# A change to a kernel

A Trainium2 kernel in raw Bass. Each change is traced through the code before it is run; then its result is given, and at the end why.

## The inputs

From the reference program:

~~~python
D_MODEL = 1024
BATCH = 1
SEQ = 256
DEPTH = 2
DEC_BATCH = 1
DEC_SEQ = 64
PAST_LEN = 512
CHUNK = 64
QBLOCK = 128
HEAD_DIM = 64
GROUP_WIDTH = D_MODEL // 4
N_GH = GROUP_WIDTH // HEAD_DIM
RMS_EPS = 1e-6
ROPE_THETA = 10000.0
LRU_WIDTH = GROUP_WIDTH
LRU_BLOCKS = N_GH
LRU_BLOCK = LRU_WIDTH // LRU_BLOCKS
CONV_W = 4
LRU_C = 8.0
MLA_HEADS = N_GH
MLA_Q_RANK = GROUP_WIDTH
MLA_KV_RANK = GROUP_WIDTH // 2
MLA_NOPE = HEAD_DIM
MLA_ROPE = HEAD_DIM // 2
MLA_V = HEAD_DIM
RET_HEADS = N_GH
RET_DK = HEAD_DIM
RET_DV = HEAD_DIM
MLSTM_HEADS = N_GH
MLSTM_DK = HEAD_DIM
MLSTM_DV = HEAD_DIM
FFN_HIDDEN = -(-8 * D_MODEL // (3 * 256)) * 256
IN_SIZES = (LRU_WIDTH, LRU_WIDTH,
            MLA_Q_RANK, MLA_KV_RANK, MLA_ROPE,
            RET_HEADS * RET_DK, RET_HEADS * RET_DK, RET_HEADS * RET_DV, RET_HEADS * RET_DV,
            MLSTM_HEADS * MLSTM_DK, MLSTM_HEADS * MLSTM_DK, MLSTM_HEADS * MLSTM_DV, MLSTM_HEADS * MLSTM_DV,
            2 * MLSTM_HEADS)
~~~

The reference program's inputs, by name, type and shape:

~~~text
x_prompt: float32 [1, 256, 1024]
x_sample: float32 [1, 64, 1024]
cache_mla_ckv: float32 [2, 1, 512, 128]
cache_mla_krope: float32 [2, 1, 512, 32]
state_lru_h: float32 [2, 1, 256]
state_lru_conv: float32 [2, 1, 3, 256]
state_ret: float32 [2, 1, 4, 64, 64]
state_mlstm_C: float32 [2, 1, 4, 64, 64]
state_mlstm_n: float32 [2, 1, 4, 64]
state_mlstm_m: float32 [2, 1, 4]
norm_mix: float32 [2, 1024]
w_in: float32 [2, 1024, 2984]
lru_conv_w: float32 [2, 4, 256]
lru_conv_b: float32 [2, 256]
lru_wa: float32 [2, 4, 64, 64]
lru_ba: float32 [2, 256]
lru_wx: float32 [2, 4, 64, 64]
lru_bx: float32 [2, 256]
lru_lambda: float32 [2, 256]
mla_q_norm: float32 [2, 256]
mla_wq_b: float32 [2, 256, 384]
mla_qn_norm: float32 [2, 64]
mla_qr_norm: float32 [2, 32]
mla_kv_norm: float32 [2, 128]
mla_kr_norm: float32 [2, 32]
mla_wkv_b: float32 [2, 128, 512]
mla_kn_norm: float32 [2, 64]
mlstm_b_if: float32 [2, 8]
out_norm: float32 [2, 1024]
w_out: float32 [2, 1024, 1024]
norm_ffn: float32 [2, 1024]
w_gu: float32 [2, 1024, 5632]
w_down: float32 [2, 2816, 1024]
~~~

## The kernel

This version passes the check below. Parts that the changes do not touch are left out, as marked.

~~~python
from contextlib import ExitStack
import numpy as np
import concourse.bass as bass
from concourse import mybir
ALU = mybir.AluOpType
ACT = mybir.ActivationFunctionType
AX = mybir.AxisListType
F32 = mybir.dt.float32
P = 128
D = 1024
KT = D // P
SEQ, DEC, PAST = 256, 64, 512
DEPTH = 2
T = SEQ + DEC
TP = 384
NT = TP // P
G = 256
# ... lines 18 to 23 left out
FT = FFN // P
CONV = 4
AW = SEQ + DEC + CONV - 1
AS = SEQ + CONV - 1
# ... lines 28 to 38 left out
C_RK, C_RV, C_RG = C_RQ + G, C_RQ + 2 * G, C_RQ + 3 * G
C_MQ = C_RQ + 4 * G
C_MK, C_MV, C_MO, C_IF = C_MQ + G, C_MQ + 2 * G, C_MQ + 3 * G, C_MQ + 4 * G
SLOT = KT * 256
SLOTS = 5
HT = T // 2
# ... lines 45 to 51 stand in the diff
MSLOTS = 3
SCORE_PARTS = ((0, 384), (448, 64))
WARM = 12
WIDE = DEC + 8
def constants():
    parts, at, n = [], {}, 0
# ... lines 58 to 68 left out
    pos = np.concatenate([np.arange(SEQ), PAST + np.arange(DEC), np.zeros(TP - T)]).astype(np.float32)
# ... lines 70 to 83 left out
    put("cross", np.concatenate([np.exp((np.arange(DEC)[None, :] + 1.0) * lg[row_head(p)][:, None])
# ... lines 85 to 101 left out
def layer_uses():
# ... lines 103 to 109 left out
    d("ql0", "ql1", "kvr")
# ... lines 111 to 136 left out
        else:
            u += [("ga0", (6,)), ("gx0_", (2,)), ("ga1", (3,)), ("gx1_", (7,)), ("rgc", (6,))]
        if h == H - 1:
            u += [("bo1", (7,))]
    u += [("rkt", (4, 5)), ("bm1", (6,))]
# ... lines 142 to 149 stand in the diff
    for q in range(NQ):
        u += [(f"ya{q}", (3 * (q % 2),)), (f"yb{q}", (3 * (q % 2) + 1,)), (f"yc{q}", (3 * (q % 2) + 2,))]
    return u
def weight_chunks():
    c = [("ql", "w_in", C_QL, 256), ("kvr", "w_in", C_KV, 168), ("mo", "w_in", C_MO, 256),
# ... lines 155 to 164 left out
LAST_USE = {"kvr": "kvr", "ql": "ql1", "mo": "moc", "mv": "mvc", "mq": "mqc", "mk": "mkc", "rq": "rq1",
            "rk": "rk1", "rg": "rgc", "rv": "rvc", "lx": "lx1", "lg": "lg1"}
LAST_USE.update({f"o{i}": f"p{i}c" if i in OUTS else f"o{2 * i + 1}" for i in range(4)})
LAST_USE.update({f"f{j}": f"fc{j}" if j else "fb0" for j in range(FT)})
LAST_USE.update({f"y{q}_2": f"yc{q}" for q in range(NQ)})
def build(nc, I, O):
    with ExitStack() as ctx:
# ... lines 172 to 178 left out
        ring = sb("ring", [P, SLOTS, SLOT])
# ... lines 180 to 186 left out
        hT = sb("hT", [P, KT, TP])
# ... lines 188 to 209 left out
        def view(base, n, **kw):
            assert base + n <= AR, (base, n)
            return arena[:, base:base + n]
        yout = hT[:, :, :].rearrange("p k n -> p (k n)").rearrange("p (t n) -> p t n", t=NT)
# ... lines 214 to 217 left out
        p1c = view(FT * T + 7 * T, T).rearrange("p (j n) -> p j n", j=2)
# ... lines 219 to 270 left out
        ktm = part(NT, G)
# ... lines 272 to 308 left out
        hp4 = ktm[:, :, :].rearrange("p t n -> p (t n)")[:, 0:4 * HT].rearrange("p (k n) -> p k n", k=4)
# ... lines 310 to 335 left out
        r3 = sb("r3", [H, DEC + H])
# ... lines 337 to 339 left out
        glb = sb("glb", [P, H + 2 * DEC])
        ps = ctx.enter_context(nc.psum_tensor("ps", [P, 8, 512], F32))
        flat = ps[:, :, :].rearrange("p b n -> p (b n)")
# ... lines 343 to 345 left out
        banks = dict(uses)
# ... lines 347 to 352 left out
        before = {}
# ... lines 354 to 360 left out
        def wait_filled(eng, use, l):
            k = banks[use][0]
            eng.wait_ge(filled[k], l * nfill[k] + order[use])
        def claim(pe, use, l):
            for prev in before[use]:
                if prev is not None:
                    k = banks[prev][0]
                    pe.wait_ge(read[k], l * nfill[k] + order[prev])
                elif l > 0:
                    for k in {banks[last[b_]][0] for b_ in banks[use]}:
                        pe.wait_ge(read[k], l * nfill[k])
                else:
                    top = max(banks[use])
                    pe.wait_ge(sem("x_turned"), top + 1)
                    if 0 in banks[use]:
                        pe.wait_ge(sem("cols_ready"), 1)
        def bank(use, a, n, rows_=P):
            base = banks[use][0] * 512
            return flat[0:rows_, base + a:base + a + n]
        made = {}
        per = {}
        def need(eng, name, l, n, k=None):
            assert per.setdefault(name, n) == n, name
            eng.wait_ge(sem(name), l * n + (n if k is None else k))
        def stepper(eng, chain):
            def step(ins, name=None, bank_read=None):
                if bank_read is not None:
                    use, l = bank_read
                    k = banks[use][0]
                    ins.then_inc(read[k], 1)
                    eng.wait_ge(read[k], l * nfill[k] + order[use])
                    return
                k = name or chain
                made[k] = made.get(k, 0) + 1
                ins.then_inc(sem(k), 1)
                eng.wait_ge(sem(k), made[k])
            return step
        def now_read(eng, use):
            eng.sem_inc(read[banks[use][0]], 1)
# ... lines 400 to 402 left out
        def wait_bank_read(eng, use, l):
            k = banks[use][0]
# ... lines 405 to 436 left out
        for l in range(DEPTH):
# ... lines 438 to 445 left out
            for a in range(2):
                rs = slice(a * HD, (a + 1) * HD)
                SMALL.append((s0c[rs, l], s0v[a]))
                CIN.append((cin[rs, l, :, a, :], cv[a]))
                SMALL.append((ct[rs, l, a::2, HD], nv[a]))
                SMALL.append((wa[rs, l, :, rs], wav[a]))
                SMALL.append((wx[rs, l, :, rs], wxv[a]))
        NTABLES = 16 * (len(SMALL[5::2]) + 1)
        @block.sync
        def _(sp):
            for e in range(2):
                half = slice(e * D // 2, (e + 1) * D // 2)
                sp.dma_start(xtm[:, 1, half], I["x_prompt"][0, P:2 * P, half]).then_inc(sem(f"x_loaded{e}"), 16)
                sp.dma_start(xtm[0:DEC, 2, half], I["x_sample"][0, :, half]).then_inc(sem(f"x_loaded{e}"), 16)
# ... lines 460 to 467 left out
            for l in range(DEPTH):
# ... lines 469 to 472 left out
                for i, (name, which, c0, n) in enumerate(CHUNKS):
# ... lines 474 to 483 left out
                    if which == "w_gu":
# ... lines 485 to 487 left out
                    elif which == "w_down":
# ... lines 489 to 493 left out
                    elif name == "kvr":
# ... lines 495 to 498 left out
                    else:
                        src = w_in if which == "w_in" else w_out
# ... lines 501 to 505 left out
            for n, (a, e) in enumerate(((0, 512), (512, 768), (896, 1024), (768, 896))):
# ... lines 507 to 509 left out
                if n < 2:
                    sp.wait_ge(sem("y_out_s"), n + 1)
                    sp.dma_start(O["ys"][0, :, a:e], yout[0:DEC, 2, a:e]).then_inc(sem("y_written"), 16)
# ... lines 513 to 527 left out
        def _(pool):
            step = stepper(pool, "pool_chain")
            def pair_halves(l):
                need(pool, "normed", l, KT)
                wait_filled(pool, "ql1", l)
                h_at = lambda j, t: hT[:, j::2, t * HT:(t + 1) * HT]
# ... lines 534 to 542 left out
            def pair_weights(l, i):
# ... lines 544 to 548 left out
                elif i == 1:
                    wait_filled(pool, "kvr", l)
# ... lines 551 to 556 left out
                elif name == "rg":
# ... lines 558 to 560 left out
                    step(nc.gpsimd.tensor_tensor(hp4, hT[:, 1::2, 0:HT], hp[:, 2], ALU.subtract))
# ... lines 562 to 568 left out
            def out_weights(l, i):
                name = f"o{OUTS[i]}"
# ... lines 571 to 610 left out
            for l in range(DEPTH):
                if l == 0:
                    for n in range(2):
                        pool.wait_ge(sem("squared"), 2 * n + 2)
                        step(nc.gpsimd.tensor_tensor(hT[:, 2 * n, 0:T], hT[:, 2 * n, 0:T], hT[:, 2 * n + 1, 0:T], ALU.add),
# ... lines 616 to 635 left out
                out(O["s_ckv"][l, 0], ckvn[0:DEC, 2, :])
# ... lines 637 to 643 left out
                out(O["s_krope"][l, 0], krr[0:DEC, 2, :])
                out(O["p_mm"][l].rearrange("b h -> h b"), mro[:, SEQ - 1:SEQ])
                out(O["s_mm"][l].rearrange("b h -> h b"), mro[:, T - 1:T])
                need(pool, "q_ready", l, 1)
                both, first = slice(QD, QD + 2), slice(QD, QD + 1)
# ... lines 649 to 655 left out
                def rotate(n):
# ... lines 657 to 659 left out
                    for q in range(4):
                        to, of = slice(32 * q, 32 * q + 32), slice(32 * (q ^ 1), 32 * (q ^ 1) + 32)
# ... lines 662 to 664 left out
                    if n < 2:
                        for a in range(2):
                            rs = slice(a * HD, (a + 1) * HD)
                            step(nc.gpsimd.tensor_tensor(qh[rs, 2 * p + a, :], raws[n][rs], t2[rs], ALU.add),
# ... lines 669 to 671 left out
                for grp in "dc":
                    if grp == "c":
                        if l == 0:
                            pool.wait_ge(sem("tables_loaded"), NTABLES)
                        pair_weights(l, PAIRS.index("rg"))
# ... lines 677 to 680 left out
                    for h in range(H if grp == "d" else 2):
                        if grp == "d" and h == 0:
                            pair_weights(l, PAIRS.index("rv"))
# ... lines 684 to 692 left out
                for i in range(len(OUTS)):
                    out_weights(l, i)
                need(pool, "lru_x_in", l, 1)
                for s, (pre, e) in enumerate((("p", SEQ), ("s", 323))):
# ... lines 697 to 700 left out
                for s, (pre, e) in enumerate((("p", SEQ - 1), ("s", AW - 1))):
# ... lines 702 to 707 left out
                if l + 1 < DEPTH:
                    for p in OUTS:
# ... lines 710 to 713 left out
                if l + 1 < DEPTH:
                    wait_filled(pool, f"yc{NQ - 1}", l)
                    for t, val in ((qh[HD:P, 0::2, :], 0.0), (qh[0:HD, 1::2, :], 0.0), (kf[:, :, T:TP], 0.0),
                                   (wt[:, :, T:576], 0.0), (qg[:, :, DEC:P], 0.0), (vaug[:, :, :, HD:HD + 1], 1.0)):
# ... lines 718 to 720 left out
        def _(pe):
            mm = nc.tensor.matmul
            def fill(ins, use):
                ins.then_inc(filled[banks[use][0]], 1)
            pe.wait_ge(sem("set_up"), 1)
            for _ in range(WARM):
                mm(ps[:, 7, 0:P], dmx[:, 0:P], dmx[:, 0:P], start=True, stop=True)
# ... lines 728 to 738 left out
            for n, k in enumerate((0, 2, 4, 5, 6, 7)):
# ... lines 740 to 745 left out
                else:
                    need(pe, "squared", 0, 2 * KT, k + 1)
                ins = mm(bank("ms1", 0, T), C("ones"), hT[:, k, 0:T], start=(k == 0), stop=(k == KT - 1))
            fill(ins, "ms1")
            def norm_sum(use, l):
                claim(pe, use, l)
                for n, k in enumerate((0, KT - 2, KT - 1)):
                    if k >= KT - 2:
                        need(pe, "squared", l, 2 * KT, k + 1)
                    else:
                        pe.wait_ge(sem("sq_six"), l)
                    ins = mm(bank(use, 0, T), C("ones"), hT[:, k, 0:T], start=(n == 0), stop=(k == KT - 1))
                fill(ins, use)
            def feature(use, l, name, c, m, right=hT, ks=range(KT)):
# ... lines 760 to 763 left out
                for k in ks:
                    if right is not hT:
# ... lines 766 to 769 left out
                    ins = mm(bank(use, 0, T, m), w[:, k, c:c + m], right[:, k, 0:T], start=(k == 0), stop=(k == KT - 1))
                if ks[-1] == KT - 1:
                    fill(ins, use)
            def pair_product(name, l, p, opens=False, closes=False):
# ... lines 774 to 777 left out
                if opens:
                    claim(pe, use, l)
                if p in (3, 5, 6, 7):
                    need(pe, "mixed", l, MADE, PAIRS.index(name) + 1)
                for k in range(KT // 2):
                    left = {1: w[:, k, 0, 0, :], 2: w[:, k, 1, 0, :], 3: s4[:, k, :], 4: w[:, k, 1, 1, :],
                            5: w[:, k, 0, 1, :], 6: s2[:, k, :], 7: s3[:, k, :]}[p]
                    right = {1: hT[:, 2 * k, 0:HT], 2: hT[:, 2 * k + 1, 0:HT], 3: hT[:, 2 * k + 1, HT:T],
                             4: hp[:, 3, k, :] if name != "rg" else hp4[:, k, :],
                             5: hp[:, 0, k, :], 6: hp[:, 2, k, :], 7: hp[:, 1, k, :]}[p]
                    ins = mm(bank(use, at * HT, HT), left, right, start=(opens and k == 0), stop=(k == KT // 2 - 1),
                             skip_group_check=True)
                if closes:
                    fill(ins, use)
            def feature_pair(name, l):
                i = PAIRS.index(name)
# ... lines 794 to 796 left out
                def one(use, at, left, right, opens=False):
                    for k in range(KT // 2):
                        ins = mm(bank(use, at * HT, HT), left(k), right(k), start=(opens and k == 0),
                                 stop=(k == KT // 2 - 1), skip_group_check=True)
                    return ins
                def half(jj, t):
                    return lambda k: hT[:, 2 * k + jj, t * HT:(t + 1) * HT]
# ... lines 804 to 841 left out
            def value_tiles(which, l, p):
                u = f"{which}t{p}"
                claim(pe, u, l)
                need(pe, "pair_made", l, NPAIR, PAIRS.index(which) + 1)
                if which == "rv":
# ... lines 847 to 857 left out
            def pair_scores(grp, l, p):
                for a in range(2):
                    claim(pe, f"{grp}s{2 * p + a}", l)
                for c, k0, q0, n in ((0, 0, 0, 256), (256, 128, 128, 128), (448, 256, 256, 64)):
                    for a in range(2):
                        use, rs = f"{grp}s{2 * p + a}", slice(a * HD, (a + 1) * HD)
                        ins = mm(bank(use, c, n), kf[rs, p, k0:k0 + P], qh[rs, 2 * p + a, q0:q0 + n], start=True, stop=True)
                        if c == 448:
                            fill(ins, use)
            def head_out(use, l, h, wready, e, state, cross):
# ... lines 868 to 871 left out
                mm(o(0), w[:, 0:128], vaug[:, 0, h, 0:e], start=True, stop=True)
                mm(o(1), w[:, 128:256], vaug[:, 0, h, 0:e], start=True, stop=False)
                mm(o(1), w[:, 256:384], vaug[:, 1, h, 0:e], start=False, stop=True)
                mm(o(2), w[:, 448:576], vaug[:, 2, h, 0:e], start=True, stop=False)
                mm(o(2), cross, state, start=False, stop=True)
                for s, tiles in enumerate(((0, 1), (2,))):
                    for t in tiles:
                        a, b_ = vw[:, h % 2, t, 0:e], ktm[:, t, h * HD:(h + 1) * HD]
                        ins = mm(bank(use, 200 + 64 * s, 64, e), a, b_, start=(t == tiles[0]), stop=(t == tiles[-1]))
                fill(ins, use)
            def column_pair(use):
                def both(c, n, left, right, start, stop):
                    base = banks[use][0] * 512 + c
                    for a in range(2):
                        ins = mm(flat[a * HD:(a + 1) * HD, base:base + n], left(a), right(a), start=start, stop=stop,
                                 skip_group_check=True)
                    return ins
                return both
            def pair_out(p, l):
# ... lines 891 to 901 left out
                both(256, DEC, values(2), lambda a: wt[:, a, 448:512], False, False)
                both(256, DEC, lambda a: s0c[:, l, p, :], lambda a: qg[:, 2 * p + a, 0:DEC], False, True)
                for c, tiles in ((320, (0, 1)), (384, (2,))):
                    for t in tiles:
                        ins = both(c, HD, lambda a: ktm[:, t, (2 * p + a) * HD:(2 * p + a + 1) * HD],
                                   lambda a: vw[:, a, t, 0:HD], False, t == tiles[-1])
                fill(ins, use)
            def pair_mean(p, l):
                claim(pe, f"cm{p}", l)
                need(pe, "c_sq", l, 2, p + 1)
                fill(mm(bank(f"cm{p}", 0, T), C("headmean"), ysm[:, p, :], start=True, stop=True), f"cm{p}")
# ... lines 913 to 927 left out
            for l in range(DEPTH):
                def latents_out(tiles):
                    for i in tiles:
                        claim(pe, f"kv{i}", l)
                        lat = pastT[:, (i - 3) * P:(i - 2) * P] if i >= 3 else ckvT[:, i * P:(i + 1) * P]
                        fill(mm(bank(f"kv{i}", 0, 512), lat, wkvb[:, :], start=True, stop=True), f"kv{i}")
# ... lines 934 to 952 left out
                    need(pe, "past_T", l, 1)
                    latents_out(PAST_TILES[0:2])
                    pe.wait_ge(sem("cols_ready"), KT // 2 + 2)
                    latents_out(PAST_TILES[2:])
                need(pe, "normed", l, KT)
# ... lines 958 to 967 stand in the diff
                    wait_bank_read(pe, "ms1", l)
                    for ll in range(DEPTH):
                        for p in range(2):
                            ins = nc.tensor.transpose(ps[:, 3, (2 * ll + p) * P:(2 * ll + p + 1) * P],
                                                      cin[:, ll, p].rearrange("q a d -> q (a d)"), ident)
# ... lines 973 to 987 left out
                for t in range(NT):
                    ins = mm(bank("qms", t, 1), qls[:, 0, t * P:(t + 1) * P], C("ones")[:, 0:1], start=True, stop=True)
                fill(ins, "qms")
                for t in range(NT):
                    claim(pe, f"qt{t}", l)
                    for p in range(2):
                        ins = mm(bank(f"qt{t}", 0, H * QD), qlT[:, p, t * P:(t + 1) * P], wqb[:, p, :],
# ... lines 995 to 1015 left out
                mm(bank("gx", 0, H), C("ones", H), r3[:, DEC:DEC + H], start=True, stop=True)
                for p in range(2):
                    ins = mm(bank("gx", H + p * DEC, DEC), C("pairrow", H)[:, p * P:(p + 1) * P], r3[:, 0:DEC],
# ... lines 1019 to 1039 left out
                for h in range(H):
# ... lines 1041 to 1045 left out
                    else:
                        turn_keys(0, "k")
                        wait_chunk(pe, "rv", l)
                        pair_product("rv", l, 1, opens=True)
# ... lines 1050 to 1055 left out
                def between(h):
                    if h == 0:
                        pair_product("rv", l, 7, closes=True)
                        pair_product("rv", l, 3, opens=True)
                        pair_product("rv", l, 4, closes=True)
# ... lines 1061 to 1066 left out
                    else:
                        wait_chunk(pe, "rg", l)
                        pair_product("rg", l, 1, opens=True)
                        pair_product("rg", l, 2)
                        pair_product("rg", l, 6, closes=True)
                        pair_product("rg", l, 5, opens=True)
                        pair_product("rg", l, 7, closes=True)
                        head_mean(0)
                def chunk_scores(h):
# ... lines 1076 to 1080 left out
                    mm(bank(u, 0, 128), q[:, 0:128], k[:, 0:128], start=True, stop=True)
                    mm(bank(u, 128, 256), q[:, 128:256], k[:, 0:256], start=True, stop=True)
                    mm(bank(u, 448, 64), q[:, 256:384], k[:, 256:320], start=True, stop=True)
                    fill(mm(bank(u, 512, 512), q[:, 256:384], k[:, 384:896], start=True, stop=True), u)
# ... lines 1085 to 1092 left out
                def weigh_values(p):
# ... lines 1094 to 1100 left out
                    both(256, DEC, values(2), lambda a: pTs[a][:, 384:384 + DEC], False, False)
                    for i in range(4):
                        ins = both(256, DEC, values(3 + i), lambda a: pTs[a][:, 512 + i * P:512 + i * P + DEC], False, i == 3)
                    fill(ins, u)
                def head_mean(p):
# ... lines 1106 to 1108 left out
                    mm(bank(u, 0, T), C("headmean"), bsq[p], start=True, stop=False, skip_group_check=True)
                    for n in range(NT):
                        w_ = P if n < 2 else DEC
                        ins = mm(bank(u, n * P, w_), zsq[p][:, n, :], ident[:, 0:w_], start=False, stop=True,
                                 skip_group_check=True)
                    fill(ins, u)
                turn_keys(0, "q")
                pair_product("rv", l, 6, closes=True)
                pair_product("rv", l, 5, opens=True)
# ... lines 1118 to 1120 left out
                for h in range(H):
# ... lines 1122 to 1127 left out
                    else:
                        need(pe, "conv_done", l, 1)
                        for t in range(2):
                            for u, w in ((f"ga{t}", wa), (f"gx{t}_", wx)):
                                claim(pe, u, l)
                                fill(mm(bank(u, 0, AW), w[:, l, t, :], xc[:, t, :], start=True, stop=True), u)
                        pair_product("rg", l, 3, opens=True)
                        pair_product("rg", l, 4, closes=True)
# ... lines 1136 to 1143 left out
                def project(n, ks):
                    u = f"o{n}"
                    if ks[0] == 6:
                        claim(pe, u, l)
                    wait_chunk(pe, f"o{n // 2}", l)
                    w = chunk(f"o{n // 2}", l, 256)
                    for k in ks:
                        need(pe, f"mix{k // 2}", l, 1)
                        ins = mm(bank(u, 0, T), w[:, k, (n % 2) * P:(n % 2 + 1) * P], mixT[:, k, :],
                                 start=(k == 6), stop=(k == 1), skip_group_check=True)
                    if ks[-1] == 1:
                        fill(ins, u)
                feature("lg0", l, "lg", 0, P)
                head_mean(1)
                pair_out(0, l)
# ... lines 1159 to 1169 stand in the diff
                    i = OUTS.index(p)
                    use = f"p{p}" + {1: "a", 2: "a", 6: "a", 5: "b", 7: "b", 3: "c", 4: "c"}[which]
                    if opens:
                        claim(pe, use, l)
                    wait_chunk(pe, f"o{p}", l)
                    if which in (3, 5, 6, 7):
                        need(pe, "mixed", l, MADE, NPAIR + i + 1)
                    if which in (4, 5, 6, 7):
                        need(pe, "mix_sums", l, 4)
                    w, _ = quarters(f"o{p}", l)
                    at = {1: 0, 2: 2, 6: 1, 5: 0, 7: 1, 3: 0, 4: 1}[which]
                    for k in ks:
                        need(pe, f"mix{k}", l, 1)
                        left = {1: w[:, k, 0, 0, :], 2: w[:, k, 1, 0, :], 3: osum[i][2][:, k, :],
                                4: w[:, k, 1, 1, :], 5: w[:, k, 0, 1, :], 6: osum[i][0][:, k, :],
                                7: osum[i][1][:, k, :]}[which]
                        right = {1: mixT[:, 2 * k, 0:HT], 2: mixT[:, 2 * k + 1, 0:HT], 3: mixT[:, 2 * k + 1, HT:T],
                                 4: msum[3][:, k, :], 5: msum[0][:, k, :], 6: msum[2][:, k, :], 7: msum[1][:, k, :]}[which]
                        ins = mm(bank(use, at * HT, HT), left, right, start=(opens and k == ks[0]), stop=(k == 0),
                                 skip_group_check=True)
# ... lines 1190 to 1223 stand in the diff
                    if p in (3, 5, 6, 7):
                        need(pe, "mixed", l, MADE, NPAIR + len(OUTS) + i + 1)
                    for k in range(n):
                        left = {1: w[:, k, 0, 0, :], 2: w[:, k, 1, 0, :], 3: sums[:, i % MSLOTS, 2, k, :],
                                4: w[:, k, 1, 1, :], 5: w[:, k, 0, 1, :], 6: sums[:, i % MSLOTS, 0, k, :],
                                7: sums[:, i % MSLOTS, 1, k, :]}[p]
                        ins = mm(bank(use, at * HT, HT), left, right(k), start=(opens and k == 0 and at == 0),
                                 stop=(closes and k == n - 1), skip_group_check=True)
                    return ins
                def first_units():
                    claim(pe, "ms2", l)
                    claim(pe, "fa0", l)
                    claim(pe, "fb0", l)
                    wait_chunk(pe, "f0", l)
                    w = chunk("f0", l, 256)
                    def squares_sum(k, n):
# ... lines 1240 to 1246 stand in the diff
                    need(pe, "sq_seven", l, 1)
                    squares_sum(0, 0)
                    fill(squares_sum(KT - 1, 1), "ms2")
                    for k in range(5, KT):
                        ins = plain("fa0", 0, k)
# ... lines 1252 to 1255 left out
                def hidden_units(j):
                    wait_chunk(pe, f"f{j}", l)
                    fa, fb, fc = f"fa{j}", f"fb{j}", f"fc{j}"
                    def raw_h(jj, t):
                        def right(k):
                            if j == 1:
                                need(pe, "h_ready", l, 4, k + 1)
                            return hT[:, 2 * k + jj, t * HT:(t + 1) * HT]
                        return right
                    def h_sum(n, made_n):
                        def right(k):
                            if j == 1 and k == 0:
                                need(pe, "h_sums", l, 4, made_n)
                            return hT[:, 2 * k, HT:T] if n is None else h3[:, n, k, :]
# ... lines 1270 to 1290 left out
                def turn_y(t, ks, b_, at, ready):
                    w = P if t < 2 else DEC
                    need(pe, "x_new", DEPTH - 1, 2 * KT, KT + ready)
# ... lines 1294 to 1296 left out
                for q in range(NQ):
# ... lines 1298 to 1304 left out
                    for r in range(3):
                        i = FT - 1 + 3 * q + r
                        wait_chunk(pe, f"y{q}_{r}", l)
                        opens, closes = r == 0, r == 2
# ... lines 1309 to 1316 left out
                        product(ya, l, i, 1, raw_a(0, 0), opens, closes)
                        if not (l == DEPTH - 1 and q == NQ - 1):
                            product(ya, l, i, 2, raw_a(1, 0), opens, closes)
                        ins = product(ya, l, i, 6, a_sum(1), opens, closes)
                        if closes:
                            fill(ins, ya)
                        product(yb, l, i, 5, a_sum(0), opens, closes)
                        ins = product(yb, l, i, 7, a_sum(None), opens, closes)
                        if closes:
                            fill(ins, yb)
                        product(yc, l, i, 3, raw_a(1, 1), opens, closes)
                        ins = product(yc, l, i, 4, a_sum(2), opens, closes)
                        if closes:
# ... lines 1330 to 1342 left out
            def tail_product(r):
                w, n = quarters(f"y{NQ - 1}_{r}", DEPTH - 1)
                for k in range(n):
                    ins = mm(ps[:, 7, 0:HT], w[:, k, 1, 0, :], aT[:, 2 * (4 * r + k) + 1, 0:HT],
# ... lines 1347 to 1360 left out
        def _(act):
# ... lines 1362 to 1379 left out
                step(A(x, x, ACT.Exp, scale=-1.0), name)
            def squares(l, which, tiles=range(KT)):
                for k in tiles:
                    if which == 0 and l == 0:
                        act.wait_ge(sem("x_turned"), k + 1)
# ... lines 1385 to 1391 stand in the diff
            def mix_gains(l, tiles):
                for k in tiles:
                    A(xgm[:, k, :], xT[:, k, :], ACT.Copy, scale=col("norm_mix", l * KT + k)).then_inc(sem("mix_gained"), 1)
            def norm_stat(use, l):
                wait_filled(act, use, l)
# ... lines 1397 to 1401 left out
            for l in range(DEPTH):
                if l == 0:
                    squares(l, 0)
                if l > 0:
                    squares(l, 0, range(KT - 2, KT))
# ... lines 1407 to 1434 left out
                wait_bank_read(act, "kvr", l)
                for t in range(NT):
                    step(A(ktm[:, t, 0:KVR], ckvn[:, t, :], ACT.Square, accum_out=small[:, 8 + t:9 + t]))
                    step(A(ktm[:, t, KVR:KVR + ROPE], krn[:, t, :], ACT.Square, accum_out=small[:, 11 + t:12 + t]))
# ... lines 1439 to 1441 left out
                def pair_first(name):
                    i = PAIRS.index(name)
# ... lines 1444 to 1456 left out
                def value_copy(which, grp, p):
                    u = f"{which}t{p}"
# ... lines 1459 to 1480 left out
                for n in range(4):
                    rs = slice(n % 2 * HD, n % 2 * HD + HD)
                    step(A(qh[rs, n, :], raw[rs, n // 2, :], ACT.Copy), "mq_ready")
# ... lines 1484 to 1495 left out
                step(A(glb[:, :], bank("gx", 0, H + 2 * DEC), ACT.Exp), "glb")
                now_read(act, "gx")
                wait_filled(act, "mkt", l)
                step(A(ktm[:, :, :].rearrange("p t n -> p (t n)"), bank("mkt", 0, NT * G), ACT.Copy), "ktm_d")
# ... lines 1500 to 1537 left out
                def conv_input(k):
                    step(A(xpad[:, k, 259:262], cols[:, ROWS["conv0"] + l * 6 + k:ROWS["conv0"] + l * 6 + k + 5:2], ACT.Copy))
                    wait_filled(act, f"lx{k}", l)
                    step(A(xpad[:, k, 3:259], bank(f"lx{k}", 0, SEQ), ACT.Copy))
                    step(A(xpad[:, k, 262:326], bank(f"lx{k}", SEQ, DEC), ACT.Copy), "xpad")
                    now_read(act, f"lx{k}")
                def gelu_input(k):
                    wait_filled(act, f"lg{k}", l)
                    step(A(lg[:, k, 0:SEQ], bank(f"lg{k}", 0, SEQ), ACT.Copy))
                    step(A(lg[:, k, AS:AW], bank(f"lg{k}", SEQ, DEC), ACT.Copy), "lg")
# ... lines 1548 to 1590 left out
                step(A(ktm[:, :, :].rearrange("p t n -> p (t n)"), bank("rkt", 0, NT * G), ACT.Copy), "ktm_c")
# ... lines 1592 to 1613 left out
                need(act, "gelu_arg", l, 1)
                sigmoid(fl(gg), one_c[:, :], "gelu_sig")
                need(act, "lru_scanned", l, 1)
                step(A(fl(an), fl(ah), ACT.Square), "h_sq")
                pair_rstd(1)
# ... lines 1619 to 1630 stand in the diff
                def gate_silu(j):
                    need(act, "gate_in", l, FT, j + 1)
                    if j >= 2:
                        need(act, "gated", l, FT, j - 1)
                    step(A(ps[:, 6 + j % 2, 0:T], cb[:, j % 2, 0:T], ACT.Silu), "silu")
                for j in range(1, FT):
                    wait_filled(act, f"fa{j}", l)
                    step(A(p1c[:, j % 2, :], bank(f"fa{j}", 0, HT), ACT.Copy), "p1_copied")
# ... lines 1639 to 1641 left out
                for q in range(NQ):
                    if l == DEPTH - 1 and q == NQ - 1:
# ... lines 1644 to 1647 left out
                        step(A(yout[0:DEC, 2, 0:512], ps[0:DEC, 0, :], ACT.Copy), "y_out_s")
# ... lines 1649 to 1651 left out
                        step(A(yout[0:DEC, 2, 512:768], ps[0:DEC, 2, 0:256], ACT.Copy), "y_out_s")
# ... lines 1653 to 1655 left out
                    step(A(p1c[:, q % 2, :], bank(f"ya{q}", 0, HT), ACT.Copy), "p1_copied")
                    if q > 0 and l + 1 < DEPTH:
                        squares(l + 1, 0, range(2 * q - 2, 2 * q))
                        mix_gains(l + 1, range(2 * q - 2, 2 * q))
            act.wait_ge(sem("y_turned"), 7)
            step(A(yout[0:DEC, 2, 768:1024], ps[0:DEC, 0, 0:256], ACT.Copy), "y_out_s")
            act.wait_ge(sem("y_turned"), 9)
            step(A(yout[:, 0:2, 896:1024], ps[:, 1, 0:256].rearrange("p (t n) -> p t n", t=2), ACT.Copy), "y_out")
            act.dma_start(O["ys"][0, :, 768:1024], yout[0:DEC, 2, 768:1024]).then_inc(sem("y_written"), 16)
        @block.vector
        def _(dve):
# ... lines 1667 to 1671 left out
            step(v.memset(xtm[DEC:P, 2, :], 0.0), "x_cleared")
            step(v.memset(hT[:, :, T:TP], 0.0), "x_cleared")
            for t in (mift[:, :, :], kf[:, :, T:TP], wt[:, :, T:576], qg[:, :, DEC:P], r1[:, T:TP], nm[:, T:TP],
# ... lines 1675 to 1680 left out
            def normalise(l, gain):
                need(dve, "rstd", l, 2, 1)
                for k in range(KT):
                    step(v.scalar_tensor_tensor(out=hT[:, k, 0:T], in0=xT[:, k, :], scalar=col(gain, l * KT + k),
# ... lines 1685 to 1747 left out
            for l in range(DEPTH):
# ... lines 1749 to 1769 left out
                def half_sums():
                    h_at = lambda j, t: hT[:, j::2, t * HT:(t + 1) * HT]
# ... lines 1772 to 1775 left out
                def pair_result(name):
# ... lines 1777 to 1786 left out
                    need(dve, "p1_copied", l, P1S, PAIRS.index(name) + 1)
# ... lines 1788 to 1799 left out
                def scans():
                    one = C("ones", H)[:, 0:1]
                    for a, e, init in ((0, SEQ, 0.0), (SEQ, T, m0[:, l:l + 1])):
# ... lines 1803 to 1807 left out
                    step(v.tensor_scalar(r3[:, 0:DEC], r2[:, SEQ:T], m0[:, l:l + 1], None, ALU.add))
                    step(v.tensor_scalar(r3[:, DEC:DEC + H], ident[0:H, 0:H], r3[:, DEC - 1:DEC], None, ALU.mult))
# ... lines 1810 to 1822 left out
                query_latents(1)
                if l == 0:
                    lam_begin()
                    half_sums()
                    key_copies(PAST_TILES, 0)
# ... lines 1828 to 1833 stand in the diff
                step(v.tensor_copy(krn[:, :, :], kvr[:, :, KVR:160]), bank_read=("kvr", l))
                sc = ktm
                need(dve, "kvr_gif_done", l, 2, 1)
                if l == 0:
                    dve.wait_ge(sem("consts_loaded"), 16 * 5)
# ... lines 1839 to 1847 left out
                f_at = banks["mgt"][0]
# ... lines 1849 to 1901 left out
                for p in range(2):
                    step(v.tensor_tensor(qg[:, 2 * p:2 * p + 2, 0:DEC], qh[:, 2 * p:2 * p + 2, SEQ:T],
                                         glb[:, H + p * DEC:H + (p + 1) * DEC].unsqueeze(1).broadcast_to([P, 2, DEC]),
# ... lines 1905 to 1964 left out
                def carry_c():
                    need(dve, "rq_ready", l, 2)
                    cr = C("cross").rearrange("p (k n) -> p k n", k=2)
                    for p in range(2):
                        step(v.tensor_tensor(qg[:, 2 * p:2 * p + 2, 0:DEC], qh[:, 2 * p:2 * p + 2, SEQ:T],
                                             cr[:, p, :].unsqueeze(1).broadcast_to([P, 2, DEC]), ALU.mult),
# ... lines 1971 to 2038 left out
                def c_pair(p):
# ... lines 2040 to 2043 left out
                    step(v.scalar_tensor_tensor(out=sst[:, p, 1, :], in0=s0c[:, l, p, :],
                                                scalar=C("cross")[:, (p + 1) * DEC - 1:(p + 1) * DEC],
# ... lines 2046 to 2078 left out
                step(v.memset(ah[:, :, SEQ:AS], 0.0))
# ... lines 2080 to 2083 left out
                step(v.memset(lg[:, :, SEQ:AS], 0.0))
# ... lines 2085 to 2089 left out
                for k in range(2):
                    step(v.tensor_tensor_scan(ah[:, k, 0:SEQ], aa[:, k, 0:SEQ], ay[:, k, 0:SEQ], 0.0, ALU.mult, ALU.add))
# ... lines 2092 to 2100 left out
                for k in range(2):
                    need(dve, "a_rstd", l, 2, k + 1)
                    step(v.tensor_tensor(mixT[:, k, 0:SEQ], gg[:, k, 0:SEQ], aw[:, k, 0:SEQ], ALU.mult))
                    step(v.tensor_tensor(mixT[:, k, SEQ:T], gg[:, k, AS:AW], aw[:, k, AS:AW], ALU.mult),
                         "mix0" if k else None)
                m_at = lambda j, t: mixT[:, j::2, t * HT:(t + 1) * HT]
                step(v.tensor_tensor(msum[0], m_at(0, 1), m_at(0, 0), ALU.subtract), "mix_sums")
# ... lines 2108 to 2117 stand in the diff
                    mid = xT[:, 2 * p:2 * p + 2, :].rearrange("p k n -> p (k n)")[:, HT:3 * HT]
                    need(dve, "p1_copied", l, P1S, NPAIR + OUTS.index(p) + 1)
                    step(v.tensor_tensor(pair_u2, pair_p1, bank(a, HT, HT), ALU.add))
                    step(v.tensor_tensor(x11, x11, pair_p1, ALU.add))
                    step(v.tensor_tensor(x11, x11, bank(a, 2 * HT, HT), ALU.add), bank_read=(a, l))
                    wait_filled(dve, b_, l)
                    step(v.tensor_tensor(pair_u34.rearrange("p (t n) -> p t n", t=2),
                                         bank(b_, 0, T).rearrange("p (t n) -> p t n", t=2),
                                         pair_u2.unsqueeze(1).broadcast_to([P, 2, HT]), ALU.add))
                    step(v.tensor_tensor(x22, x22, pair_u34[:, HT:T], ALU.add))
                    step(v.tensor_tensor(x22, x22, bank(b_, 0, HT), ALU.add), bank_read=(b_, l))
                    step(v.tensor_tensor(mid, mid, pair_u34, ALU.add))
                    wait_filled(dve, c, l)
# ... lines 2131 to 2146 stand in the diff
                                         rstd[:, :].unsqueeze(1).broadcast_to([P, 2, T]), ALU.mult), "h_ready")
                dve.wait_ge(sem("a_out"), l + 1)
                now_made(dve, "arena_f")
                h_at = lambda j, t: hT[:, j::2, t * HT:(t + 1) * HT]
                step(v.tensor_tensor(h3[:, 0], h_at(0, 1), h_at(0, 0), ALU.subtract), "h_sums")
# ... lines 2152 to 2161 left out
                def gate_up(j):
                    fa, fb, fc = f"fa{j}", f"fb{j}", f"fc{j}"
                    c = cb[:, j % 2, :]
                    p1 = p1c[:, j % 2, :]
                    need(dve, "p1_copied", l, P1S, NPAIR + len(OUTS) + j)
# ... lines 2167 to 2195 left out
                for q in range(NQ):
                    ya, yb, yc = f"ya{q}", f"yb{q}", f"yc{q}"
                    p1 = p1c[:, q % 2, :]
                    x11, x22 = xT[:, 2 * q, 0:HT], xT[:, 2 * q + 1, HT:T]
                    mid = xT[:, 2 * q:2 * q + 2, :].rearrange("p k n -> p (k n)")[:, HT:3 * HT]
                    need(dve, "p1_copied", l, P1S, NPAIR + len(OUTS) + FT + q)
# ... lines 2202 to 2215 left out
                    if q > 0 and l + 1 < DEPTH:
                        need(dve, "squared", l + 1, 2 * KT, 2 * q)
                        for k in range(max(2 * q - 2, 1), 2 * q):
                            step(v.tensor_tensor(hT[:, 0, 0:T], hT[:, 0, 0:T], hT[:, k, 0:T], ALU.add),
                                 "sq_six" if k == KT - 3 else None)
                    wait_filled(dve, yc, l)
                    step(v.tensor_tensor(mid, mid, bank(yc, 0, T), ALU.add), "x_new")
                    now_read(dve, yc)
                    if tail:
                        dve.wait_ge(sem("tail_done"), 1)
                        step(v.tensor_tensor(x11, x11, ps[:, 7, 0:HT], ALU.add), "x_new")
                    else:
                        now_made(dve, "x_new")
# ... lines 2229 to 2238 left out
_STATES = [("ckv", lambda t: (t, KVR)), ("krope", lambda t: (t, ROPE)), ("lru_h", lambda t: (G,)),
           ("lru_conv", lambda t: (CONV - 1, G)), ("ret", lambda t: (H, HD, HD)),
           ("mC", lambda t: (H, HD, HD)), ("mn", lambda t: (H, HD)), ("mm", lambda t: (H,))]
_OUTS = [("yp", (1, SEQ, D)), ("ys", (1, DEC, D))]
_OUTS += [(f"{s}_{n}", (DEPTH, 1) + f(t)) for s, t in (("p", SEQ), ("s", DEC)) for n, f in _STATES]
# ... lines 2244 to 2249 left out
    arrays, ins, outs = {}, {}, {}
# ... lines 2251 to 2253 left out
        ins[name] = nc.dram_tensor(f"in_{name}", a.shape, _mybir.dt.from_np(a.dtype), kind="ExternalInput").ap()
# ... lines 2255 to 2262 left out
~~~

## The check

Each version is built for the chip and then run in the instruction-level simulator with its race detector on. The run must end, and the outputs must be finite and agree with the reference within bounds. A version can fail by a data race, a semaphore race, a deadlock, NaN or inf, wrong values, a read of memory that it has not written, or a refusal by the build. The simulator fills memory that was never written with NaN and refuses most reads of bytes that still belong to an earlier tile.

## Change 1, to the kernel above

~~~diff
--- before.py
+++ after.py
@@ -45,7 +45,8 @@
 NQ = KT // 2
 PAIRS = ("mo", "mv", "mq", "mk", "rv", "rg")
 NPAIR = len(PAIRS)
-OUTS = (2, 3)
+OUTS = (0, 1)
+NEW_ORDER = (4, 5, 0, 1, 2, 3, 6, 7)
 MIXES = FT - 1 + 3 * NQ
 MADE = NPAIR + len(OUTS) + MIXES
 P1S = NPAIR + len(OUTS) + FT - 1 + NQ
@@ -142,8 +143,8 @@
     u += [(f"cs{h}", (2 + h % 2,)) for h in range(H)]
     d("lg0", "lg1")
     u += [("cp0", (4,)), ("cm0", (2,)), ("cp1", (5,)), ("cm1", (7,)), ("am0", (6,)), ("am1", (7,))]
-    u += [(f"o{n}", (n,)) for n in range(4)]
-    u += [("p2a", (4,)), ("p2c", (5,)), ("p3a", (6,)), ("p3c", (7,)), ("p2b", (0,)), ("p3b", (1,))]
+    u += [(f"o{n}", (n - 4,)) for n in range(4, KT)]
+    u += [("p0a", (4,)), ("p0c", (5,)), ("p1a", (6,)), ("p1c", (7,)), ("p0b", (0,)), ("p1b", (1,))]
     u += [("ms2", (3,)), ("fa0", (0,)), ("fb0", (2,))]
     for j in range(1, FT):
         u += [(f"fa{j}", (3 * (j % 2),)), (f"fb{j}", (3 * (j % 2) + 1,)), (f"fc{j}", (3 * (j % 2) + 2,))]
@@ -958,10 +959,15 @@
                 claim(pe, "kvr", l)
                 wait_chunk(pe, "kvr", l)
                 w = chunk("kvr", l, 168)
-                for t in range(NT):
+                for t in range(NT - 1):
                     for k in range(KT):
-                        ins = mm(bank("kvr", t * 168, 168), hT[:, k, t * P:(t + 1) * P], w[:, k, :],
-                                 start=(k == 0), stop=(k == KT - 1))
+                        mm(bank("kvr", t * 168, 168), hT[:, k, t * P:(t + 1) * P], w[:, k, :],
+                           start=(k == 0), stop=(k == KT - 1))
+                base = banks["kvr"][0] * 512 + 2 * 168
+                for k in range(KT):
+                    rs = slice(k % 2 * DEC, k % 2 * DEC + DEC)
+                    ins = mm(flat[rs, base:base + 168], hT[:, k, SEQ:T], w[:, k, :], start=(k < 2), stop=(k >= KT - 2),
+                             skip_group_check=True)
                 fill(ins, "kvr")
                 if l == 0:
                     pe.wait_ge(sem("cin_loaded"), 16 * len(CIN))
@@ -1159,11 +1165,11 @@
                 pair_scores("c", l, 1)
                 feature("lg1", l, "lg", P, P)
                 pair_mean(0, l)
-                for n in range(3):
+                for n in range(4, 7):
                     project(n, (6, 7))
                 pair_out(1, l)
-                project(3, (6, 7))
-                for n in range(4):
+                project(7, (6, 7))
+                for n in range(4, KT):
                     project(n, (2, 3))
                 pair_mean(1, l)
                 def out_product(p, which, ks, opens=False, closes=False):
@@ -1190,34 +1196,36 @@
                     if closes:
                         fill(ins, use)
                 early, late, every = (3, 1), (2,), (3, 1, 2, 0)
-                out_product(2, 1, early, opens=True)
-                out_product(2, 2, early)
-                out_product(2, 3, early, opens=True)
+                out_product(0, 1, early, opens=True)
+                out_product(0, 2, early)
                 need(pe, "h_sq", l, 1)
                 for t in range(2):
                     claim(pe, f"am{t}", l)
                     fill(mm(bank(f"am{t}", 0, AW), C("headmean"), an[:, t, :], start=True, stop=True), f"am{t}")
-                for n in range(4):
+                for n in range(4, KT):
                     project(n, (4, 5))
-                for which in (1, 2, 3):
-                    out_product(2, which, late)
-                out_product(3, 1, early + late, opens=True)
-                out_product(3, 2, early + late)
-                for n in range(4):
+                for which in (1, 2):
+                    out_product(0, which, late)
+                out_product(1, 1, early + late, opens=True)
+                out_product(1, 2, early + late)
+                out_product(0, 3, early + late, opens=True)
+                for n in (4, 5):
                     project(n, (0, 1))
                 for which in (1, 2, 3):
-                    out_product(2, which, (0,))
+                    out_product(0, which, (0,))
                 for which in (1, 2):
-                    out_product(3, which, (0,))
-                out_product(2, 6, every, closes=True)
-                out_product(2, 5, every, opens=True)
-                out_product(2, 7, every, closes=True)
-                out_product(2, 4, every, closes=True)
-                out_product(3, 6, every, closes=True)
-                out_product(3, 5, every, opens=True)
-                out_product(3, 7, every, closes=True)
-                out_product(3, 3, every, opens=True)
-                out_product(3, 4, every, closes=True)
+                    out_product(1, which, (0,))
+                out_product(0, 6, every, closes=True)
+                out_product(0, 5, every, opens=True)
+                out_product(0, 7, every, closes=True)
+                out_product(0, 4, every, closes=True)
+                out_product(1, 6, every, closes=True)
+                out_product(1, 5, every, opens=True)
+                out_product(1, 7, every, closes=True)
+                out_product(1, 3, every, opens=True)
+                out_product(1, 4, every, closes=True)
+                for n in (6, 7):
+                    project(n, (0, 1))
                 def product(use, l, i, p, right, opens, closes):
                     w, n = quarters(MIX_CHUNKS[i], l)
                     at = {1: 0, 2: 2, 6: 1, 5: 0, 7: 1, 3: 0, 4: 1}[p]
@@ -1240,7 +1248,7 @@
                         need(pe, "squared", l, 2 * KT, KT + k + 1)
                         return mm(bank("ms2", 0, T), C("ones"), hT[:, k, 0:T], start=(n == 0), stop=(n == 1))
                     def plain(use, q, k):
-                        need(pe, "x_gained", l, KT, k + 1)
+                        need(pe, "x_gained", l, KT, NEW_ORDER.index(k) + 1)
                         return mm(bank(use, 0, T), w[:, k, q * P:(q + 1) * P], xg[:, k, :], start=(k == 0), stop=(k == KT - 1))
                     for k in range(5):
                         plain("fa0", 0, k)
@@ -1385,7 +1393,7 @@
                     elif which == 0:
                         need(act, "x_new", l - 1, 2 * KT, KT + k + 1)
                     else:
-                        need(act, "x_new", l, 2 * KT, k + 1)
+                        need(act, "x_new", l, 2 * KT, NEW_ORDER.index(k) + 1)
                     step(A(hT[:, k, 0:T], xT[:, k, :], ACT.Square), "squared")
                     if which == 1:
                         step(A(xg[:, k, :], xT[:, k, :], ACT.Copy, scale=col("norm_ffn", l * KT + k)), "x_gained")
@@ -1619,12 +1627,13 @@
                 for t in range(2):
                     wait_filled(act, f"am{t}", l)
                     rsqrt_(l, aw[:, t, :], bank(f"am{t}", 0, AW), 1, name="a_rstd", use=f"am{t}")
-                squares(l, 1, range(4))
+                squares(l, 1, (4, 5))
                 for p in OUTS:
-                    need(act, "x_new", l, 2 * KT, 2 * p)
+                    need(act, "x_new", l, 2 * KT, 2 * p + 2)
                     wait_filled(act, f"p{p}a", l)
                     step(A(pair_p1, bank(f"p{p}a", 0, HT), ACT.Copy), "p1_copied")
                     squares(l, 1, range(2 * p, 2 * p + 2))
+                squares(l, 1, (6, 7))
                 norm_stat("ms2", l)
                 act.preload_act_table_set("silu_and_others")
                 need(act, "arena_f", l, 1)
@@ -1828,6 +1837,10 @@
                 latent_sum()
                 wait_filled(dve, "kvr", l)
                 kvr = bank("kvr", 0, 504).rearrange("p (t n) -> p t n", t=NT)
+                other = ktm[0:DEC, 2, 0:168]
+                step(v.tensor_copy(other, kvr[DEC:P, 2, :]))
+                step(v.memset(kvr[DEC:P, 2, :], 0.0))
+                step(v.tensor_tensor(kvr[0:DEC, 2, :], kvr[0:DEC, 2, :], other, ALU.add))
                 step(v.tensor_copy(mift[:, :, :].rearrange("p t (g n) -> p t g n", g=2)[:, :, :, 0:H],
                                    kvr[:, :, 160:168].rearrange("p t (g n) -> p t g n", g=2)), "mif_copied")
                 step(v.tensor_copy(ckvn[:, :, :], kvr[:, :, 0:KVR]))
@@ -2108,10 +2121,10 @@
                 step(v.tensor_tensor(msum[2], m_at(1, 1), msum[0], ALU.subtract), "mix_sums")
                 step(v.tensor_tensor(msum[1], m_at(1, 1), m_at(0, 1), ALU.subtract), "mix_sums")
                 step(v.tensor_tensor(msum[3], m_at(1, 0), msum[2], ALU.subtract), "mix_sums")
-                def squares_so_far(n):
-                    need(dve, "squared", l, 2 * KT, KT + n)
-                    step(v.tensor_tensor(hT[:, 0, 0:T], hT[:, 0, 0:T], hT[:, n - 1, 0:T], ALU.add),
-                         "sq_seven" if n == KT - 1 else None)
+                def add_squares(k):
+                    need(dve, "squared", l, 2 * KT, KT + max(NEW_ORDER.index(k), NEW_ORDER.index(0)) + 1)
+                    step(v.tensor_tensor(hT[:, 0, 0:T], hT[:, 0, 0:T], hT[:, k, 0:T], ALU.add),
+                         "sq_seven" if k == 6 else None)
                 def out_pair(p):
                     a, b_, c = (f"p{p}{x}" for x in "abc")
                     x11, x22 = xT[:, 2 * p, 0:HT], xT[:, 2 * p + 1, HT:T]
@@ -2131,16 +2144,22 @@
                     step(v.tensor_tensor(mid, mid, bank(c, 0, T), ALU.add), "x_new")
                     now_read(dve, c)
                     now_made(dve, "x_new")
-                for n in range(4):
+                def out_unit(n):
                     wait_filled(dve, f"o{n}", l)
                     step(v.tensor_tensor(xT[:, n, :], xT[:, n, :], bank(f"o{n}", 0, T), ALU.add), "x_new")
                     now_read(dve, f"o{n}")
-                    if n > 1:
-                        squares_so_far(n)
-                for p in OUTS:
-                    squares_so_far(2 * p)
-                    out_pair(p)
-                    squares_so_far(2 * p + 1)
+                out_unit(4)
+                out_unit(5)
+                out_pair(0)
+                add_squares(4)
+                add_squares(5)
+                add_squares(1)
+                out_pair(1)
+                add_squares(2)
+                out_unit(6)
+                add_squares(3)
+                out_unit(7)
+                add_squares(6)
                 need(dve, "rstd", l, 2, 2)
                 for k in range(4):
                     step(v.tensor_tensor(hT[:, 2 * k:2 * k + 2, 0:T], xg[:, 2 * k:2 * k + 2, :],
~~~

### Trace

1. Hunks in order.
 - `OUTS` becomes `(0, 1)`; `NEW_ORDER` is added. `MADE` and `P1S` use only `len(OUTS)`.
 - `layer_uses`: o4..o7 take banks 0..3; p0a 4, p0c 5, p1a 6, p1c 7, p0b 0, p1b 1.
 - PE kvr: tile 2 is split by parity of k onto partitions 0:64 and 64:128.
 - PE `project` calls: n = 4..7, chunks o2 and o3.
 - PE out products: pairs 0 and 1, product 3 of pair 0 opened later, (0, 1) parts of units 6 and 7 last.
 - `plain` waits and ACT `squares` waits go through `NEW_ORDER`.
 - ACT: squares (4, 5), pairs, (6, 7).
 - DVE kvr: `other` in ktm, a PSUM memset, an add in PSUM.
 - DVE: `add_squares`, `out_unit`, new sequence.

2. kvr matmuls. Tile 2 occupies columns 336..503 of the bank. k=0 writes partitions 0:64 with start, k=1 writes 64:128 with start; k=2..5 add by parity; k=6 and 7 stop. Does the start at k=1 clear the bits of the k=0 half? The Trainium skill's PSUM page puts the zero region at the bank times the written quadrants, so k=1 clears quadrants 2 and 3 only. The starts also clear bits of tiles 0 and 1, but their groups are finished and clearing leaves data alone. Output starts at 0 and 64 are legal column tiles, and both have full K=128. `hT[:, k, SEQ:T]` gives 64 columns, matching 64 output rows. `fill(ins)` sits on k=7, and matmuls complete in order, so it covers all eight.

3. DVE merge. `wait_filled(dve, "kvr", l)` precedes it. The copy takes PSUM partitions 64:128 into SBUF partitions 0:64, 168 columns within the 256 of `ktm[:, 2]`. The memset writes fp32 to PSUM, 4-byte legal. The add has one PSUM input and one SBUF input, both starting at partition 0. Every operation goes through `step`, which waits on its own completion, so the same-engine read-after-write is covered. Result: rows 0:64 hold odd plus even, rows 64:128 hold zero. Formerly `hT[:, :, T:TP]`, cleared by the `x_cleared` memset, gave zero there too. The later `ckvn`, `krn` and `mift` copies therefore see the same values.

4. Is ktm free there? ACT writes `ktm[:, t, 0:KVR]` only after `wait_bank_read(act, "kvr", l)`, and the read increment is on the `krn` copy, after the add that reads `other`. In layer 1 the former contents were read by matmuls issued before kvr, which complete first. ACT's work before that wait lies in lines left out, as does `part`; nothing printed uses ktm between. Since ACT's own ktm writes follow `wait_bank_read`, other ktm users must already be finished close to this point, though the new writes come a few operations earlier.

5. Can another engine touch the kvr bank during the DVE writes? PE goes on to the transposes in bank 3 after `wait_bank_read(pe, "ms1", l)`, and any later claimant of the kvr bank needs its read count, which comes after. No printed ACT instruction reads kvr. Closed.

6. Bank order. Bank 0: o4, p0b, fa0; PE fills o4 at `project(4, (0, 1))`, p0b at product 7, fa0 later. Bank 1: o5, p1b. Bank 2: cm0, o6, fb0. Bank 3: o7, ms2. Bank 4: cp0, p0a. Bank 5: cp1, p0c. Bank 6: am0, p1a. Bank 7: cm1, am1, p1c. PE's claims follow each list. o6 and o7 stay open through the pair products, but nothing else claims banks 2 and 3 until `first_units`.

7. Accumulation groups. p0a: product 1 opens with k=3, product 2 at column 320, product 6 at 160 closes. The bits beyond the first are clear, so first writes overwrite. p0c now opens with k=3 from `early + late`, then k=0, then product 4 at column 160 closes. Terms of product 3 are 3,1,2,0, each once. Pair 1's product 3 runs `every` with opens. Project: k 6,7,2,3,4,5,0,1 for each of n=4..7, start at 6, fill at ks[-1]=1. Correct.

8. Chunk ring. Projects 4..7 need o2 and o3 while o0 and o1 remain resident. With five slots, would o3 wait on something PE has not issued? Four out chunks are alive together, as before, and lg1 precedes project 4. The exact list is left out; if the four follow one another, the chunk five before o3 lies ahead of it by at least one non-out chunk, all issued by then. `LAST_USE` gives o0→p0c, o1→p1c, o2→o5, o3→o7, each the true last reader in PE order. f0 cannot depend on any of them under that order, and the later f chunks wait on fills PE makes without needing them.

9. x_new counts. DVE: unit 4 →1, unit 5 →2, pair 0 mid →3 and `now_made` →4, pair 1 →5, 6, unit 6 →7, unit 7 →8. `NEW_ORDER` = 4,5,0,1,2,3,6,7 gives indices+1: k=4:1, 5:2, 0:3, 1:4, 2:5, 3:6, 6:7, 7:8. They agree. The ACT guard before pair_p1: p=0 needs 2, p=1 needs 4; at 4, pair 0 has finished with `pair_p1`.

10. add_squares. `squared` has the same order. k=4: needs max(0,2)+1=3, so hT[0] and hT[4] exist; k=5: 3; k=1: 4; k=2: 5; k=3: 6; k=6: 7. hT[0] sums 0,4,5,1,2,3,6, seven terms, with `sq_seven` at the last. PE adds k=7 after squared 16. Correct and complete.

11. Deadlock search. DVE unit 4 and 5 wait for projects 4 and 5, which PE issues without any DVE read of this group. p0b's claim needs o4 read: done. ACT copies p0a, filled by product 6. DVE pair 0 finishes; ACT squares 0,1; DVE `add_squares(4..1)` passes. p1b's claim needs o5 read: done. p1a, p1b, p1c fill, then o6 and o7. `add_squares(2)` at squared 13 needs ACT's square of 2, after x_new 5. `add_squares(3)` needs 14, available at x_new 6. Unit 7 follows, then `add_squares(6)` needs 15 from x_new 7. ms2, fa0 and fb0 claims need o7, p0b and o6 read. No cycle.

12. plain. xg k=0 waits 3, k=3 waits 6, k=4 waits 1, k=5 waits 2, k=6 waits 7, k=7 waits 8; ACT gains follow each square in order. Correct.

13. Aliasing by new timing. xg[4:6] and hT[4:6] are now written while PE still reads mixT, msum and osum[0]. Formerly units 4 and 5 were written after p2c, so only osum[0] is newly exposed. PE and Pool readers of the normalised hT are done, as o4 is filled after lg1 and the rg pair. The places of xg and osum are in lines left out, so this stays an unseen risk. Units 6 and 7 read mixT after p1c: DVE's FFN normalisation waits for rstd, downstream of ms2 and o7. Pool's loop `for p in OUTS` has its body left out; what it overwrites after p1c cannot be seen.

14. Weighing. Counts, bank orders, groups and values close. The riskiest new access is the DVE write to ktm and the kvr bank, closed by `wait_filled(dve, "kvr", l)` before it and ACT's `wait_bank_read(act, "kvr", l)` after it. What remains is a possible race through unseen aliasing. The forecast is a pass.

Verdict before the run: it passes the check (chance of passing: 77 in 100).

### Result

The version passed the check.

## Why change 1 passed

A near version failed with a data race:

~~~text
RaceCondition: Single-core race (core 0)
WRITE(ring) without proper synchronization with prior op READ(ring) which is PE instruction #661, but this WRITE is only synchronized with PE instructions through #657. The current op is SDMA packets on HWDGE queue of SP (qSPDynamicHW) engines 0,1,2,3,4,5,6,7,8,9,10,11,12,13,14,15 (#57 on engine 0).
Prior Instruction I-2584 :  PE Matmult wait:S[mix0]>=1 out=[dt.float32@ps_set:[[4096, 128], [1, 160]]] in=[dt.float32@work_set+7168:[[10770, 128], [1, 160]], dt.float32@ring_set+4224:[[10240, 128], [1, 128]]] start_tensor_calc=False stop_tensor_calc=True tile_size=(128, 128) tile_position=(0, 0) 
[cut]
~~~

From that version to this one:

~~~diff
--- before.py
+++ after.py
@@ -1217,7 +1217,7 @@
                     out_product(1, which, (0,))
                 out_product(0, 6, every, closes=True)
-                out_product(0, 4, every, closes=True)
                 out_product(0, 5, every, opens=True)
                 out_product(0, 7, every, closes=True)
+                out_product(0, 4, every, closes=True)
                 out_product(1, 6, every, closes=True)
                 out_product(1, 5, every, opens=True)
~~~

The easiest place to break is the reuse of chunk `o0`'s ring slot. `LAST_USE` names the bank use whose completion frees a chunk: `f"p{i}c" if i in OUTS`. With `OUTS = (0, 1)`, chunk `o0` is released by `p0c`. The wait itself on the SP queue is in lines left out. That release is sound only if `p0c`'s closing product follows every PE read of `o0`.

The passing order is 6, 5, 7, 4. Product 5 reads `w[:, k, 0, 1, :]`. Product 4 reads `w[:, k, 1, 1, :]` and closes `p0c` last.

The near version issued product 4 before 5 and 7. Its message shows a ring WRITE ordered only through PE #657, while #661 still reads the ring. #661 writes 160 columns at the start of bank 0 with start False and stop True. That fits product 5 into `p0b` at k=0, the last of four matmuls. #657 is then likely the last matmul of product 4. Product 7 takes its left side from `osum`, not the ring.

Pair 1 also ends with product 4, and `o5` and `o7` are the last uses of `o2` and `o3`.

The rule comes from the code's `LAST_USE` and the message: the use that frees a slot must end after the slot's last read.

The trace in hindsight. The forecast was right. Step 8 decided it: it maps `o0` to `p0c` and finds "each the true last reader in PE order", which is the property the near version lost. It states this in a clause and does not list 6, 5, 7, 4 beside it.

The counts in steps 9 and 10 recount correctly, from x_new 1 to 8 and seven squared terms.

Step 8's chunk sequence, step 4's ktm users, and step 13's places of xg and osum and Pool's loop rested on left-out lines. The pass settles these for the simulated run: no race and no deadlock was reported. Behaviour on the chip is not run.

To carry over. When matmul products that share a weight slot are reordered or moved to other chunks, check that the use named in the release table still closes after the last matmul that reads that slot.
